# A change to a kernel

A Trainium2 kernel in Tile for eight cores. Each change is traced through the code before it is run; then its result is given, and at the end why.

## The inputs

From the reference program:

~~~python
D_MODEL = 1024
BATCH = 1
SEQ = 1024
DEPTH = 1
HEAD_DIM = 64
ATT_HEADS = 8
ATT_WIDTH = ATT_HEADS * HEAD_DIM
RWKV_HEADS = 8
RWKV_WIDTH = RWKV_HEADS * HEAD_DIM
MIX_WIDTH = ATT_WIDTH + RWKV_WIDTH
D_FF = 2816
N_DIRS = 2
DECAY_LORA = 64
ICLR_LORA = 64
GATE_LORA = 128
DILATED_PATTERNS = ((128, 1), (512, 4), (2048, 16))
ROPE_THETA = 10000.0
NORM_EPS = 1e-6
GN_EPS = 64e-5
ATT_IN = 3 * ATT_WIDTH
RWKV_IN = 3 * RWKV_WIDTH + N_DIRS * DECAY_LORA + N_DIRS * ICLR_LORA + GATE_LORA
IN_WIDTH = ATT_IN + RWKV_IN
kernel_name = "hymba_rwkv7_dilated_macaron_block"
_drawn_inputs = setup_float32
def setup_float32(seed: int = 0) -> dict:
    key = jax.random.key(0)
    keys = iter(jax.random.split(key, 40))
    def rnd(shape, scale):
        return scale * jax.random.normal(next(keys), (DEPTH,) + shape, jnp.float32)
    def gain(shape):
        return 1.0 + rnd(shape, 0.05)
    def unif(shape, lo, hi):
        return jax.random.uniform(next(keys), (DEPTH,) + shape, jnp.float32, lo, hi)
    x = jax.random.normal(next(keys), (BATCH, SEQ, D_MODEL), jnp.float32)
    return {
        "x": x,
        "ffn1_pre_g": gain((D_MODEL,)),
        "ffn1_w_gate": rnd((D_MODEL, D_FF), D_MODEL ** -0.5),
        "ffn1_w_up": rnd((D_MODEL, D_FF), D_MODEL ** -0.5),
        "ffn1_w_down": rnd((D_FF, D_MODEL), D_FF ** -0.5),
        "ffn1_post_g": gain((D_MODEL,)),
        "mix_pre_g": gain((D_MODEL,)),
        "w_in": rnd((D_MODEL, IN_WIDTH), D_MODEL ** -0.5),
        "rwkv_mu_prev": unif((RWKV_IN,), 0.0, 0.5),
        "rwkv_mu_next": unif((RWKV_IN,), 0.0, 0.5),
        "rwkv_w0": unif((N_DIRS, RWKV_WIDTH), -4.0, 1.0),
        "rwkv_w2": rnd((N_DIRS, DECAY_LORA, RWKV_WIDTH), 0.5 * DECAY_LORA ** -0.5),
        "rwkv_a0": rnd((N_DIRS, RWKV_WIDTH), 0.3),
        "rwkv_a2": rnd((N_DIRS, ICLR_LORA, RWKV_WIDTH), 0.5 * ICLR_LORA ** -0.5),
        "rwkv_g2": rnd((GATE_LORA, RWKV_WIDTH), GATE_LORA ** -0.5),
        "rwkv_k_k": 0.85 + rnd((RWKV_WIDTH,), 0.05),
        "rwkv_k_a": gain((RWKV_WIDTH,)),
        "rwkv_r_k": rnd((RWKV_HEADS, HEAD_DIM), 0.1),
        "rwkv_lnx_w": gain((RWKV_WIDTH,)),
        "rwkv_lnx_b": rnd((RWKV_WIDTH,), 0.02),
        "attn_out_g": gain((ATT_WIDTH,)),
        "w_out": rnd((MIX_WIDTH, D_MODEL), MIX_WIDTH ** -0.5),
        "mix_post_g": gain((D_MODEL,)),
        "ffn2_pre_g": gain((D_MODEL,)),
        "ffn2_w_gate": rnd((D_MODEL, D_FF), D_MODEL ** -0.5),
        "ffn2_w_up": rnd((D_MODEL, D_FF), D_MODEL ** -0.5),
        "ffn2_w_down": rnd((D_FF, D_MODEL), D_FF ** -0.5),
        "ffn2_post_g": gain((D_MODEL,)),
    }
def setup_float32(seed=0):
    import zlib
    import numpy as np
    out = dict(_drawn_inputs(seed))
    spreads = {}
    factors = {'rwkv_w2': 4.219,
     'rwkv_k_k': 123.809,
     'rwkv_k_a': 2.857,
     'rwkv_lnx_w': 3.8,
     'rwkv_lnx_b': 23.374,
     'ffn2_post_g': 3.939,
     'attn_out_g': 3.042,
     'rwkv_r_k': 4.221}
    for name, (base, spread) in spreads.items():
        noise = np.random.default_rng([zlib.crc32(name.encode()), seed]).standard_normal(out[name].shape)
        drawn = base * np.exp(spread * noise) if base else spread * noise
        out[name] = __import__('jax').numpy.asarray(drawn.astype(out[name].dtype))
    for name, factor in factors.items():
        out[name] = (out[name] * factor).astype(out[name].dtype)
    return out
def setup_inputs():
    return {k: jnp.asarray(v).astype(jnp.bfloat16) for k, v in setup_float32(0).items()}
~~~

## The kernel

This version passes the check below.

~~~python
import math
import ml_dtypes
import numpy as np
import concourse.bass as bass
from concourse import mybir
A = mybir.AluOpType
F = mybir.ActivationFunctionType
X = mybir.AxisListType.X
BF = mybir.dt.bfloat16
F32 = mybir.dt.float32
GRP = [list(range(8))]
D, FF, H, HD, S = 1024, 2816, 8, 64, 1024
ALL = ("core_a", "core_b", "hbm")
CW = math.exp(-0.5)
KAPPA = 1.194731830736173
def input_shard_spec():
    return {
        "x": (None, ("core_a", "core_b"), None),
        "ffn1_w_gate": (None, None, "hbm"),
        "ffn1_w_up": (None, None, "hbm"),
        "ffn1_w_down": (None, "hbm", None),
        "rwkv_w0": (None, None, ALL),
        "rwkv_w2": (None, None, None, ALL),
        "rwkv_a0": (None, None, ALL),
        "rwkv_a2": (None, None, None, ALL),
        "rwkv_g2": (None, None, ALL),
        "rwkv_k_k": (None, ALL),
        "rwkv_k_a": (None, ALL),
        "rwkv_r_k": (None, ALL, None),
        "rwkv_lnx_w": (None, ALL),
        "rwkv_lnx_b": (None, ALL),
        "attn_out_g": (None, ALL),
    }
def _consts():
    p = np.arange(128)
    ident = np.eye(128)
    m = np.arange(128)[None, :]
    sel_r = ((p[:, None] < 64) & (p[:, None] == m % 64)).astype(float)
    sel_k = ((p[:, None] >= 64) & (p[:, None] - 64 == m % 64)).astype(float)
    s, t = (p % 64)[:, None], np.arange(64)[None, :]
    d1 = p[:, None] >= 64
    lt = np.where(d1, s > t, s < t).astype(float)
    le = np.where(d1, s >= t, s <= t).astype(float)
    gt = np.where(d1, t > s, t < s).astype(float)
    i64 = (s == t).astype(float)
    blk = p[:, None] // 64 == m // 64
    us = [blk & op(p[:, None], m) for op in (np.less_equal, np.less, np.greater_equal, np.greater)]
    inv = 10000.0 ** (-np.arange(0, 64, 2) / 64.0)
    tok = np.arange(8)[None, :] * 128 + p[:, None]
    ang = tok[:, :, None] * inv
    cos = np.concatenate([np.cos(ang)] * 2, 2)
    sin = np.concatenate([-np.sin(ang), np.sin(ang)], 2)
    cosqk = np.stack([cos * KAPPA, cos], 2).reshape(128, 1024)
    sinqk = np.stack([sin * KAPPA, sin], 2).reshape(128, 1024)
    d = np.abs(np.arange(1920)[None, :] - 896 - p[:, None])
    cnt = (d <= 64).astype(int) + ((d % 4 == 0) & (d <= 256)) + (d % 16 == 0)
    bias = np.array([-1e30, 0.0, 6.625, 10.5])[cnt]
    parts = dict(ident=ident, sel_r=sel_r, sel_k=sel_k, i64=i64,
                 mm=np.concatenate([-lt, le], 1), mn=np.concatenate([lt, le], 1), mx=-gt,
                 u0=np.concatenate(us[0:2], 1), u1=np.concatenate(us[2:4], 1),
                 cos=cosqk, sin=sinqk, bias=bias)
    off, o = {}, 0
    for k, v in parts.items():
        off[k] = (o, o + v.shape[1])
        o += v.shape[1]
    md = np.zeros((8, 8, 128))
    for j in range(8):
        md[j, j, :] = -1.0
    return np.concatenate(list(parts.values()), 1).astype(ml_dtypes.bfloat16), off, md.reshape(8, 1024).astype(ml_dtypes.bfloat16)
def kernel(tc, ins, outs):
    nc = tc.nc
    PE, V, ACT, G, SP = nc.tensor, nc.vector, nc.scalar, nc.gpsimd, nc.sync
    out = outs[0]
    cdata, off, mdata = _consts()
    cdram = nc.inline_tensor(cdata, name="kconsts")
    mdram = nc.inline_tensor(mdata, name="kmd")
    ncon = cdata.shape[1]
    EARLY = off['cos'][0]
    from contextlib import ExitStack
    with ExitStack() as top:
        cp = top.enter_context(tc.sbuf_pool(name="cp", bufs=1))
        sp = top.enter_context(tc.sbuf_pool(name="sp", bufs=1))
        wins = ExitStack()
        wip = wins.enter_context(tc.sbuf_pool(name="win", bufs=1, side="right"))
        wps = ExitStack()
        wp1 = wps.enter_context(tc.sbuf_pool(name="wp1", bufs=1))
        xs2 = wp1.tile([128, 2, D], BF, name="xs2")
        pid = SP.partition_id()
        par = pid % 2
        for j in range(2):
            o_ = par * 128 if j == 0 else 128 - par * 128
            SP.dma_start(out=xs2[:, j, :], in_=ins["x"][0][bass.ds(o_, 128), :])
        xs = xs2[:, 0, :]
        con = cp.tile([128, EARLY], BF, name="con")
        ACT.dma_start(out=con[:, 0:128], in_=cdram[:, 0:128])
        def C(k):
            a, b = off[k]
            return con[:, a:b] if b <= EARLY else con2[:, a - EARLY:b - EARLY]
        mhalf = cp.tile([128, 8], F32, name="mhalf")
        G.memset(mhalf[:], -0.5)
        def gcol(name, eng=SP):
            b = cp.tile([128, 8], BF, name=name + "_gb")
            eng.dma_start(out=b[:], in_=ins[name][0].rearrange("(k p) -> p k", p=128))
            return b
        def grow(name, n=D, pool=cp):
            t = pool.tile([128, n], BF, name=name + "_gr")
            SP.dma_start(out=t[:], in_=ins[name][0:1, :].broadcast_to([128, n]))
            return t
        gp1 = gcol("ffn1_pre_g", ACT)
        yall = cp.tile([128, 8, 128], BF, name="yall")
        SYNC = mybir.DependencyInfo(mybir.DependencyClass.Sync, mybir.DependencyReason.DATA)
        NOSYNC = mybir.DependencyInfo(mybir.DependencyClass.NoSync, mybir.DependencyReason.DATA)
        def after(d_, trig):
            tc.add_manual_dep(d_.ins, trig.ins.name, SYNC, reason="collective first")
        def gate(trig):
            g = sp.tile([1, 1], F32, name="gate_t", bufs=4)
            m = G.memset(g[:], 0.0)
            tc.add_manual_dep(m.ins, trig.ins.name, NOSYNC, reason="behind the send")
            return m
        def rstd_of(ss):
            v = sp.tile([128, 1], F32, name="rs_v", bufs=2)
            V.scalar_tensor_tensor(v[:], ss[:, 0:1], 1e-6, ss[:, 1:2], A.add, A.add)
            r = sp.tile([128, 1], F32, name="rs_r", bufs=2)
            G.tensor_tensor(r[:], v[:], mhalf[:, 0:1], A.pow)
            return r
        HH = [slice(0, 512), slice(512, 1024)]
        def sumsq(srcs):
            ss = sp.tile([128, 2], F32, name="ss", bufs=2)
            for i in range(2):
                junk = sp.tile([128, 512], BF, name="junk", bufs=2)
                ACT.activation(junk[:], srcs[i], F.Square, scale=1.0 / 32, accum_out=ss[:, i:i + 1])
            return ss
        def transpose_in(xn, gb, psum, tag):
            hT = []
            for i in range(2):
                pt = psum.tile([128, 4, 128], BF, name="ptr", tag=tag)
                for k in range(4):
                    PE.transpose(pt[:, k, :], xn[i][:, k * 128:(k + 1) * 128], C("ident"))
                t = sp.tile([128, 4, 128], BF, name=f"hT{i}")
                V.tensor_tensor(t[:], pt[:], gb[:, 4 * i:4 * i + 4].unsqueeze(2).broadcast_to([128, 4, 128]), A.mult)
                hT.append(t)
            return lambda k: hT[k // 4][:, k % 4, :]
        def postnorm(pf, gq, src, scale, dst):
            pg = []
            for i in range(2):
                t = sp.tile([128, 512], F32, name="pn_t", bufs=2)
                V.scalar_tensor_tensor(t[:], pf[i][:], scale, gq[:, HH[i]], A.mult, A.mult)
                pg.append(t)
            r = rstd_of(sumsq([p[:] for p in pf]))
            for i in range(2):
                V.scalar_tensor_tensor(dst[i][:], pg[i][:], r[:], src[:, HH[i]], A.mult, A.add)
            def fin(keep):
                for i in range(2):
                    V.scalar_tensor_tensor(keep[:, HH[i]], pg[i][:], r[:], src[:, HH[i]], A.mult, A.add)
            return fin
        wi = wip.tile([128, 8, 3456], BF, name="wi")
        F1 = [(0, 2), (2, 3), (5, 3), (8, 3)]
        src_g = ins["ffn1_w_gate"][0].rearrange("(k p) n -> p k n", p=128)
        src_u = ins["ffn1_w_up"][0].rearrange("(k p) n -> p k n", p=128)
        src_d = ins["ffn1_w_down"][0].rearrange("(c p) n -> p c n", p=128)
        wgu = []
        for i, (f0, nf) in enumerate(F1):
            t = wp1.tile([128, 2, 8, nf * 128], BF, name=f"wgu{i}")
            wgu.append(t)
        wd1 = wp1.tile([128, 11, D], BF, name="wd1")
        win = ins["w_in"][0].rearrange("(k p) n -> p k n", p=128)
        prow = cp.tile([16, 128], BF, name="prow")
        G.memset(prow[:], 0.0)
        wbd = cp.tile([128, 2, 128], BF, name="wbd")
        G.memset(wbd[:], 0.0)
        w0r = cp.tile([1, 128], BF, name="w0r")
        g2s = cp.tile([128, 64], BF, name="g2s")
        lnw, lnb, ago = (cp.tile([128, 64], BF, name=n_) for n_ in ("lnw", "lnb", "ago"))
        gpm, gp2 = cp.tile([128, 8], BF, name="gpm"), cp.tile([128, 8], BF, name="gp2")
        gq1 = wp1.tile([128, D], BF, name="gq1")
        on128, on64 = cp.tile([128, 128], BF, name="on128"), cp.tile([64, 1], BF, name="on64")
        on1, onf = cp.tile([1, 128], BF, name="on1"), cp.tile([128, 128], F32, name="onf")
        for t in (on128, on64, on1, onf):
            G.memset(t[:], 1.0)
        row = lambda i, n=1: prow[i:i + n, :]
        row2 = lambda i: prow[i:i + 1, :].rearrange("o (a b) -> o a b", b=64)
        small = []
        for i, nm in enumerate(("rwkv_mu_prev", "rwkv_mu_next")):
            m = ins[nm][0]
            small += [(row(3 * i, 3), m[1536:1920].rearrange("(l p) -> l p", p=128)),
                      (row2(6 + i), m[0:1024].rearrange("(a n) -> a n", n=512)[:, bass.ds(pid * 64, 64)].unsqueeze(0)),
                      (prow[8 + i:9 + i, 0:64], m[bass.ds(pid * 64 + 1024, 64)].unsqueeze(0))]
        small.append((row(10), ins["rwkv_a0"][0].rearrange("d c -> (d c)").unsqueeze(0)))
        for i, v1 in enumerate((ins["rwkv_k_k"][0], ins["rwkv_k_a"][0], ins["rwkv_r_k"][0, 0])):
            small.append((row2(11 + i), v1.unsqueeze(0).broadcast_to([2, 64]).unsqueeze(0)))
        small.append((gpm[:], ins["mix_pre_g"][0].rearrange("(k p) -> p k", p=128)))
        small.append((gq1[:], ins["ffn1_post_g"][0:1, :].broadcast_to([128, D])))
        for i, nm in enumerate(("rwkv_w2", "rwkv_a2")):
            for dd in range(2):
                small.append((wbd[64 * dd:64 * dd + 64, i, 64 * dd:64 * dd + 64], ins[nm][0, dd]))
        small.append((w0r[:], ins["rwkv_w0"][0].rearrange("d c -> (d c)").unsqueeze(0)))
        small.append((g2s[:], ins["rwkv_g2"][0]))
        for t, nm in ((lnw, "rwkv_lnx_w"), (lnb, "rwkv_lnx_b"), (ago, "attn_out_g")):
            small.append((t[:], ins[nm][0:1, :].broadcast_to([128, 64])))
        small.append((con[:, 128:], cdram[:, 128:EARLY]))
        small.append((gp2[:], ins["ffn2_pre_g"][0].rearrange("(k p) -> p k", p=128)))
        def load(o_, i_, n=2):
            d_ = SP.dma_start(out=o_, in_=i_)
            for _ in range(min(n, len(small))):
                a_, b_ = small.pop(0)
                SP.dma_start(out=a_, in_=b_)
            return d_
        def load_wi(a_, b_, g=None):
            d_ = load(wi[:, :, a_:b_], win[:, :, a_:b_], 3)
            if g is not None:
                after(d_, g)
        for i, (f0, nf) in enumerate(F1):
            for u, sr in enumerate((src_g, src_u)):
                load(wgu[i][:, u], sr[:, :, f0 * 128:(f0 + nf) * 128], 0 if i < 1 else 2)
        for o in (0, 4, 8):
            n = min(4, 11 - o)
            load(wd1[:, o:o + n, :], src_d[:, o:o + n, :])
        load_wi(2560, 3456)
        load_wi(1536, 2048)
        while small:
            a_, b_ = small.pop(0)
            SP.dma_start(out=a_, in_=b_)
        fall = [wp1.tile([128, 8, 512], BF, name=f"fall{i}") for i in range(2)]
        fmine = [wp1.tile([128, 512], BF, name=f"fmine{i}") for i in range(2)]
        h1 = sp.tile([128, D], F32, name="h1")
        with tc.psum_pool(name="f1a", bufs=1) as pfp, tc.psum_pool(name="f1b", bufs=4) as ps:
            hT2 = wp1.tile([128, 8, 2, 128], BF, name="hT2")
            for j in range(2):
                ss = sp.tile([128, 1], F32, name="ss1", bufs=2)
                junk = wp1.tile([128, D], BF, name="junk1", bufs=2)
                if j == 0:
                    ACT.activation(junk[:], xs2[:, j, :], F.Square, scale=1.0 / 32, accum_out=ss[:])
                else:
                    V.tensor_tensor_reduce(junk[:], xs2[:, j, :], xs2[:, j, :], 1.0 / 1024, 0.0, A.mult, A.add, ss[:])
                V.tensor_scalar(ss[:], ss[:], 1e-6, None, A.add)
                r = sp.tile([128, 1], F32, name="rs_r", bufs=2)
                G.tensor_tensor(r[:], ss[:], mhalf[:, 0:1], A.pow)
                xn = wp1.tile([128, D], BF, name="xn1", bufs=2)
                V.tensor_scalar(xn[:], xs2[:, j, :], r[:], None, A.mult)
                pt = ps.tile([128, 8, 128], BF, name="ptr", tag="gu")
                for k in range(8):
                    PE.transpose(pt[:, k, :], xn[:, k * 128:(k + 1) * 128], C("ident"))
                V.tensor_tensor(hT2[:, :, j, :], pt[:], gp1[:].unsqueeze(2).broadcast_to([128, 8, 128]), A.mult)
            aT = wp1.tile([128, 11, 256], BF, name="aT1")
            for i, (f0, nf) in enumerate(F1):
                for j in range(nf):
                    gu = ps.tile([128, 2, 256], F32, name="gu")
                    for u in range(2):
                        for k in range(8):
                            PE.matmul(gu[:, u, :], wgu[i][:, u, k, j * 128:(j + 1) * 128], hT2[:, k].rearrange("p a b -> p (a b)"),
                                      start=(k == 0), stop=(k == 7))
                    sl = wp1.tile([128, 256], BF, name="sl", bufs=2)
                    ACT.activation(sl[:], gu[:, 0], F.Silu)
                    V.tensor_tensor(aT[:, f0 + j, :], sl[:], gu[:, 1], A.mult)
            pf2 = [[pfp.tile([128, 512], F32, name=f"pf{j}{i}") for i in range(2)] for j in range(2)]
            def down(j, hh, last=True):
                for c in range(11):
                    PE.matmul(pf2[j][hh][:], aT[:, c, 128 * j:128 * j + 128],
                              wd1[:, c, hh * 512:(hh + 1) * 512], start=(c == 0), stop=(c == 10 and last))
            pp = PE.partition_id()
            ptn = (pp // 2) * 2 + (1 - pp % 2)
            with tc.collective(replica_groups=GRP, shared_outs=[f_[:] for f_ in fall], sems=2) as cc:
                for hh in range(2):
                    down(1, hh)
                    if hh == 0:
                        ACT.activation(fmine[hh][:], pf2[1][hh][:], F.Copy)
                    else:
                        V.tensor_copy(fmine[hh][:], pf2[1][hh][:])
                    cc.remote_dma_broadcast_einops(fall[hh][:], fmine[hh][:], remote_sem=cc.sems[hh], repeat="R p f -> S p R f")
                g1 = gate(cc.last_trigger)
                for hh in range(2):
                    cc.wait_inc(cc.sems[hh], 16, acquire=[fall[hh][:]])
            for hh in range(2):
                down(0, hh, False)
            for hh in range(2):
                PE.matmul(pf2[0][hh][:], C("ident"), fall[hh][:, bass.ds(ptn, 1), :].rearrange("p a b -> p (a b)"), start=False, stop=True)
            for o in (2048, 0, 512, 1024):
                load_wi(o, o + 512, g1)
            pcp = ps.tile([128, 16], BF, name="pcp", tag="gu")
            PE.transpose(pcp[:], prow[:], con[0:16, 0:16])
            pcol, pcb, cen = cp.tile([128, 16], F32, name="pcol"), cp.tile([128, 16], BF, name="pcb"), cp.tile([128, 5], F32, name="cen")
            ACT.activation(pcol[:], pcp[:], F.Copy)
            ACT.activation(pcb[:], pcp[:], F.Copy)
            G.tensor_tensor(cen[:, 0:3], pcol[:, 0:3], pcol[:, 3:6], A.add)
            G.tensor_tensor(cen[:, 3:5], pcol[:, 6:10:2], pcol[:, 7:10:2], A.add)
            G.tensor_scalar(cen[:], cen[:], -1.0, 1.0, A.mult, A.add)
            a0c, kkc, kac = (pcol[:, i:i + 1] for i in range(10, 13))
            omka = cp.tile([128, 1], F32, name="omka")
            G.tensor_scalar(omka[:], kac, -1.0, 1.0, A.mult, A.add)
            dum = sp.tile([1, 1], F32, name="dum")
            hb = [sp.tile([128, 512], BF, name=f"hb{i}") for i in range(2)]
            keep = postnorm(pf2[0], gq1, xs, 0.5, hb)
        wps.close()
        exs = ExitStack()
        ex = exs.enter_context(tc.sbuf_pool(name="ex", bufs=1, reuse_waits="tile"))
        con2 = ex.tile([128, ncon - EARLY], BF, name="con2")
        mdt = ex.tile([8, 1024], BF, name="mdt")
        everyR = ex.tile([128, 8, 192], BF, name="everyR")
        everyA = ex.tile([128, 8, 196], BF, name="everyA")
        lall = ex.tile([128, 8, 3, 130], BF, name="lall")
        mineR = wip.tile([128, 8, 192], BF, name="mineR")
        mineA = wip.tile([128, 8, 196], BF, name="mineA")
        lm = wip.tile([128, 3, 130], BF, name="lm")
        lt_ = wip.tile([128, 384], BF, name="lt_")
        G.memset(lm[:], 0.0)
        qT, kT = ex.tile([128, 1024], BF, name="qT"), ex.tile([128, 1024], BF, name="kT")
        for t in (qT, kT):
            G.memset(t[64:128, :], 0.0)
        G.memset(kT[64:72, :], 1.0)
        G.memset(mineA[:, :, 192:196], 1.0)
        HF = [slice(0, 64), slice(64, 128)]
        v3 = lambda ap: ap.rearrange("p (a b) -> p a b", b=128)
        c16 = lambda ap: ap.rearrange("p (c t) -> p c t", t=64)
        cs = lambda c: slice(64 * c, 64 * c + 64)
        hs = lambda h: slice(512 * h, 512 * h + 512)
        bc = lambda k, n: C(k).unsqueeze(1).broadcast_to([128, n, off[k][1] - off[k][0]])
        def E(name, shape=(128, 1024), dt=BF):
            return ex.tile(list(shape), dt, name=name, tag=dict(tmp="th", kka="kx", prod="sqk").get(name, name))
        with tc.psum_pool(name="zps", bufs=7) as zp, tc.psum_pool(name="zpt", bufs=1) as zpt:
            hT = transpose_in(hb, gpm, zp, "zt")
            rz = rstd_of(sumsq([t[:] for t in hb]))
            ACT.activation(dum[:], rz[0:1, :], F.Sigmoid)
            keep(h1)
            def zcols(o, n):
                zt = zp.tile([128, 512], F32, name="zt")
                for k in range(8):
                    PE.matmul(zt[:, 0:n], hT(k), wi[:, k, o:o + n], start=(k == 0), stop=(k == 7))
                return zt
            zt = zcols(3072, 384)
            ACT.activation(lt_[:], zt[:, 0:384], F.Copy, scale=rz[:])
            zl = zpt.tile([128, 3, 128], BF, name="zl")
            for l in range(3):
                PE.transpose(zl[:, l, :], lt_[:, 128 * l:128 * l + 128], C("ident"))
            for l in range(3):
                ACT.activation(lm[:, l, 1:129], zl[:, l, :], F.Copy, scale=cen[:, l:l + 1])
            for l in range(3):
                V.scalar_tensor_tensor(lm[:, l, 2:130], zl[:, l, :], pcol[:, l:l + 1], lm[:, l, 2:130], A.mult, A.add)
                V.scalar_tensor_tensor(lm[:, l, 0:128], zl[:, l, :], pcol[:, 3 + l:4 + l], lm[:, l, 0:128], A.mult, A.add)
            def zout(o, dst, on_act):
                zt = zcols(o, 512)
                z3 = zt[:].rearrange("p (c d) -> p c d", d=64)
                if on_act:
                    ACT.activation(dst, z3, F.Copy, scale=rz[:])
                else:
                    V.tensor_scalar(dst, z3, rz[:], None, A.mult)
            with tc.collective(replica_groups=GRP, shared_outs=[everyR[:], lall[:], everyA[:]], sems=3) as cc:
                r1, r2, r3 = cc.sems
                cc.remote_dma_broadcast_einops(lall[:].rearrange("p r l f -> p r (l f)"), lm[:].rearrange("p l f -> p (l f)"),
                                               remote_sem=r2, repeat="R p f -> S p R f")
                for j, o in ((0, 1536), (2, 2560), (1, 2048)):
                    zout(o, mineR[:, :, 64 * j:64 * j + 64], j % 2 == 0)
                cc.remote_dma_broadcast_einops(everyR[:], mineR[:], remote_sem=r1, rearrange="R p S f -> S p R f")
                g1 = gate(cc.last_trigger)
                after(SP.dma_start(out=con2[:], in_=cdram[:, EARLY:]), g1)
                after(SP.dma_start(out=mdt[:], in_=mdram[:, :]), g1)
                dkr, dv = E("dkr", (128, 2, 3, 128)), E("dv", (64, 3, 64))
                for j, (rk, v_) in enumerate(((pcol[:, 6:7], pcol[0:64, 8:9]), (pcol[:, 7:8], pcol[0:64, 9:10]), (cen[:, 3:4], cen[0:64, 4:5]))):
                    V.tensor_scalar(dkr[:, 0, j], C("sel_k"), rk, None, A.mult)
                    V.tensor_scalar(dkr[:, 1, j], C("sel_r"), rk, None, A.mult)
                    V.tensor_scalar(dv[:, j], C("i64")[0:64], v_, None, A.mult)
                zout(0, mineA[:, :, 0:64], False)
                cc.wait_inc(r2, 16, acquire=[lall[:]])
                cc.wait_inc(r1, 16, acquire=[everyR[:]])
                ZU = lambda shape=(128, 512), dt=F32: zp.tile(list(shape), dt, name="zt")
                tc.no_sync_barrier()
                V.tensor_tensor(lall[:, 1:8, :, 1], lall[:, 1:8, :, 1], lall[:, 0:7, :, 129], A.add)
                V.tensor_tensor(lall[:, 0:7, :, 128], lall[:, 0:7, :, 128], lall[:, 1:8, :, 0], A.add)
                th, sgd = E("th"), E("sgd")
                ACT.activation(v3(th[:]), lall[:, :, 0, 1:129], F.Tanh)
                sgw = E("sgw", (128, 8, 128))
                for hh in range(2):
                    pl = ZU((128, 4, 128))
                    PE.matmul(pl[:], on1[:], w0r[:].unsqueeze(1).broadcast_to([1, 4, 128]), start=True, stop=False)
                    for i in range(4):
                        PE.matmul(pl[:, i, :], th[:, 512 * hh + 128 * i:512 * hh + 128 * i + 128], wbd[:, 0, :], start=False, stop=(i == 3))
                    ACT.activation(sgw[:, 4 * hh:4 * hh + 4, :], pl[:], F.Sigmoid)
                aa = E("aa")
                for hh in range(2):
                    pl = ZU()
                    PE.matmul(pl[:], wbd[:, 1, :], lall[:, 4 * hh:4 * hh + 4, 1, 1:129], start=True, stop=True)
                    ACT.activation(aa[:, hs(hh)], pl[:], F.Sigmoid, bias=a0c)
                ACT.activation(v3(sgd[:]), lall[:, :, 2, 1:129], F.Sigmoid)
                EI, Ei, EX = E("EI"), E("Ei"), E("EX")
                pd = []
                for q in range(4):
                    pl = ZU((128, 2, 2, 128))
                    for i in range(2):
                        for dd in range(2):
                            PE.matmul(pl[HF[dd], i].rearrange("p a b -> p (a b)"), sgw[:, 2 * q + i, HF[dd]], C("u%d" % dd), start=True, stop=True)
                    ACT.activation(v3(EX[:])[:, 2 * q:2 * q + 2], pl[:, :, 1], F.Exp, scale=-CW)
                    pd.append(pl)
                zrk, zv = E("zrk", (128, 1026)), E("zv", (64, 1026))
                for t in (zrk, zv):
                    G.memset(t[:, 0:1], 0.0)
                    G.memset(t[:, 1025:1026], 0.0)
                pt = ZU((128, 1024), BF)
                for i in range(8):
                    PE.transpose(pt[:, 128 * i:128 * i + 128], everyR[:, i, 0:128], C("ident"))
                V.tensor_copy(zrk[:, 1:1025], pt[:])
                pt = ZU((64, 1024), BF)
                for i in range(8):
                    PE.transpose(pt[:, 128 * i:128 * i + 128], everyR[:, i, 128:192], C("ident"))
                V.tensor_copy(zv[:, 1:1025], pt[:])
                TAPS = ((0, 0), (2, 1), (1, 2))
                K2, R2, sqk = E("K2"), E("R2"), E("sqk")
                for hh in range(2):
                    pk = ZU()
                    for i, j in TAPS:
                        PE.matmul(pk[:], dkr[:, 0, j], zrk[:, 512 * hh + (0, 2, 1)[j]:512 * hh + (0, 2, 1)[j] + 512], start=(j == 0), stop=(j == 2))
                    V.tensor_copy(K2[:, hs(hh)], pk[:])
                    ACT.activation(sqk[:, hs(hh)], pk[:], F.Square, scale=kkc)
                kx = E("kx")
                kxi = V.tensor_scalar(kx[:], K2[:], kkc, None, A.mult)
                for hh in range(2):
                    pk = ZU()
                    for i, j in TAPS:
                        PE.matmul(pk[:], dkr[:, 1, j], zrk[:, 512 * hh + (0, 2, 1)[j]:512 * hh + (0, 2, 1)[j] + 512], start=(j == 0), stop=(j == 2))
                    ACT.activation(R2[:, hs(hh)], pk[:], F.Copy)
                pss = ZU((128, 8))
                for i in range(8):
                    PE.matmul(pss[:, i:i + 1], sqk[0:64, 128 * i:128 * i + 128], on64[:], start=True, stop=True)
                ssm = E("ssm", (128, 8), F32)
                V.tensor_scalar(ssm[:], pss[:], 1e-24, None, A.max)
                for q, pl in enumerate(pd):
                    ACT.activation(v3(EI[:])[:, 2 * q:2 * q + 2], pl[:, :, 0], F.Exp, scale=-CW)
                    ACT.activation(v3(Ei[:])[:, 2 * q:2 * q + 2], pl[:, :, 0], F.Exp, scale=CW)
                DC = E("DC", (128, 16), F32)
                V.tensor_copy(DC[0:64], c16(EI[0:64])[:, :, 63])
                V.tensor_copy(DC[64:128], c16(EI[64:128])[:, :, 0])
                zout(512, mineA[:, :, 64:128], True)
                rdg = E("rdg", (128, 8, 128))
                rinv = []
                for hh in range(2):
                    q4 = slice(4 * hh, 4 * hh + 4)
                    G.tensor_tensor(ssm[:, q4], ssm[:, q4], mhalf[:, q4], A.pow)
                    V.tensor_tensor(rdg[:, q4], bc("ident", 4), ssm[:, q4].unsqueeze(2).broadcast_to([128, 4, 128]), A.mult)
                    pl = ZU()
                    PE.matmul(pl[:], on128[:], rdg[:, q4, :], start=True, stop=True)
                    rinv.append(pl)
                kk, kka, kd, tmp = E("kk"), E("kka"), E("kd"), E("tmp")
                AR = E("AR", (128, 16, 2, 64))
                be, ka = E("be"), E("ka")
                G.tensor_scalar(tmp[:], aa[:], kac, omka[:], A.mult, A.add)
                for hh in range(2):
                    V.tensor_tensor(kk[:, hs(hh)], kx[:, hs(hh)], rinv[hh][:], A.mult)
                V.tensor_tensor(kka[:], kk[:], aa[:], A.mult)
                V.tensor_tensor(AR[:, :, 0, :], c16(kk[:]), c16(EX[:]), A.mult)
                V.tensor_tensor(be[:], kka[:], Ei[:], A.mult)
                V.tensor_tensor(AR[:, :, 1, :], c16(R2[:]), c16(EI[:]), A.mult)
                V.tensor_tensor(kd[:], K2[:], tmp[:], A.mult)
                V.tensor_tensor(ka[:], kd[:], Ei[:], A.mult)
                prod = E("prod")
                G.tensor_tensor(prod[:], R2[:], kd[:], A.mult)
                zout(1024, mineA[:, :, 128:192], False)
                cc.remote_dma_broadcast_einops(everyA[:], mineA[:], remote_sem=r3, rearrange="R p S f -> S p R f")
                trig = gate(cc.last_trigger)
                cc.wait_inc(r3, 16, acquire=[everyA[:]])
        wins.close()
        pre = top.enter_context(tc.sbuf_pool(name="pre", bufs=1, side="right", reuse_waits="tile"))
        G2 = [(0, 4), (4, 4), (8, 4), (12, 4), (16, 6)]
        s2g = ins["ffn2_w_gate"][0].rearrange("(k p) n -> p k n", p=128)
        s2u = ins["ffn2_w_up"][0].rearrange("(k p) n -> p k n", p=128)
        s2d = ins["ffn2_w_down"][0].rearrange("(c p) n -> p c n", p=128)
        gqm, gq2 = grow("mix_post_g", pool=pre), grow("ffn2_post_g", pool=pre)
        wo = pre.tile([128, 8, D], BF, name="wo_t")
        for s_ in range(2):
            d_ = SP.dma_start(out=wo[64 * s_:64 * s_ + 64], in_=ins["w_out"][0][512 * s_:512 * s_ + 512, :].rearrange(
                "(c d) n -> d c n", d=64))
            after(d_, trig)
        w2 = []
        def load_gu(i, pool, trig):
            f0, nf = G2[i]
            t = pool.tile([128, 2, 8, nf * 128], BF, name=f"w2gu{i}")
            for u, sr in enumerate((s2g, s2u)):
                after(SP.dma_start(out=t[:, u], in_=sr[:, :, f0 * 128:(f0 + nf) * 128]), trig)
            w2.append(t)
        NPRE = 1
        for i in range(NPRE):
            load_gu(i, pre, trig)
        with ExitStack() as mx:
            bp = mx.enter_context(tc.sbuf_pool(name="bp", bufs=1, reuse_waits="tile"))
            pu = mx.enter_context(tc.psum_pool(name="pu", bufs=4))
            pa = mx.enter_context(tc.psum_pool(name="pa", bufs=2))
            py = mx.enter_context(tc.psum_pool(name="py", bufs=1))
            TAG = dict(
                       lg="t2", osq="t1", WU="Nr", base="Xb", ysq="Kt", Ys="t3", oa="t3",  rdg="f", prod="f", aa="g",
                       X0="X", X1="X", X2="X", X3="X", X4="X", X5="X", Y1="Y", Y2="Y", Y3="Y", Y4="Y",
                       Rc="R", R1="R", R2i="R", R3="R", R4="R", R5="R")
            def B(name, shape=(128, 1024), dt=BF):
                t = TAG.get(name, name)
                return bp.tile(list(shape), dt, name=name, tag=t, bufs=2 if t in "XYR" else 1)
            def U(shape=(128, 512), dt=F32):
                return pu.tile(list(shape), dt, name="u", tag="u")
            def PA(shape=(128, 512), dt=F32):
                return pa.tile(list(shape), dt, name="pa", tag="pa")
            def mm(o, l, r, start=True, stop=True):
                PE.matmul(o, l, r, start=start, stop=stop)
            def each(fn, per, evac):
                nb = 512 // per
                for b in range(16 // nb):
                    pw = U((128, nb, per))
                    for c in range(nb):
                        for dd in range(2):
                            fn(pw[HF[dd], c, :], HF[dd], b * nb + c)
                    evac(pw, slice(b * nb, (b + 1) * nb))
            o_b = off["bias"][0] - EARLY
            junk2 = B("junk2", (128, 512))
            nm, nm2 = B("nm", (128, 8), F32), B("nm2", (128, 2, 8), F32)
            P = B("P", (128, 8, 1024))
            max_todo = [(a_, b_) for a_ in range(8) for b_ in range(2)]
            exp_todo = [(a_, b_) for b_ in range(2) for a_ in range(8)]
            def att_max(n):
                for _ in range(n):
                    qt, hh = max_todo.pop(0)
                    s_ps = PA()
                    PE.matmul(s_ps[:], qT[:, 128 * qt:128 * qt + 128], kT[:, hs(hh)], start=True, stop=True)
                    y0 = o_b + 896 - 128 * qt + 512 * hh
                    V.tensor_tensor_reduce(junk2[:], s_ps[:], con2[:, y0:y0 + 512], 1.0, -1e30, A.add, A.max,
                                           nm2[:, hh, qt:qt + 1])
                if not max_todo:
                    V.tensor_tensor(nm[:], nm2[:, 0], nm2[:, 1], A.max)
                    nmb = B("nmb", (128, 8))
                    V.tensor_copy(nmb[:], nm[:])
                    pm = PA((8, 128), BF)
                    PE.transpose(pm[:], nmb[:], C("ident"))
                    V.tensor_tensor(v3(qT[64:72]), pm[:].unsqueeze(1).broadcast_to([8, 8, 128]), v3(mdt[:]), A.mult)
            def att_exp(n):
                for _ in range(min(n, len(exp_todo))):
                    kt, hh = exp_todo.pop(0)
                    sT = PA()
                    y0 = o_b + 896 - 128 * kt + 512 * hh
                    PE.matmul(sT[:], C("ident"), con2[:, y0:y0 + 512], start=True, stop=False)
                    PE.matmul(sT[:], kT[:, 128 * kt:128 * kt + 128], qT[:, hs(hh)], start=False, stop=True)
                    ACT.activation(P[:, kt, hs(hh)], sT[:], F.Exp, scale=0.125 / KAPPA)
            fl = lambda ap: ap.rearrange("p u t -> p (u t)")
            MT, NT, Nr = B("MT", (128, 16, 128)), B("NT", (128, 16, 128)), B("Nr", (128, 16, 128))
            each(lambda o, p, c: mm(o, be[p, cs(c)], fl(AR[p, c])), 128,
                 lambda pw, s_: V.tensor_tensor(MT[:, s_, :], pw[:], bc("mm", 4), A.mult))
            xi = []
            Xn = B("X0", (128, 16, 64))
            each(lambda o, p, c: mm(o, AR[p, c, 0, :], be[p, cs(c)]), 64,
                 lambda pw, s_: xi.append(V.tensor_tensor(Xn[:, s_, :], pw[:], bc("mx", 8), A.mult)))
            def evn(pw, s_):
                ACT.activation(Nr[:, s_, :], pw[:], F.Copy)
                G.tensor_tensor(NT[:, s_, :], Nr[:, s_, :], bc("mn", 4), A.mult)
            each(lambda o, p, c: mm(o, ka[p, cs(c)], fl(AR[p, c])), 128, evn)
            qk4 = everyA[:, :, 0:128].rearrange("p r (u f) -> p r u f", f=32)
            t1, t2 = B("t1"), B("t2")
            t1i = V.tensor_tensor(v3(t1[:]), everyA[:, :, 0:128], v3(C("cos")), A.mult)
            tc.add_manual_dep(t1i.ins, xi[-1].ins.name, NOSYNC, reason="rwkv first")
            t24 = t2[:].rearrange("p (r u f) -> p r u f", u=4, f=32)
            sn4 = C("sin").rearrange("p (r u f) -> p r u f", u=4, f=32)
            for e in range(2):
                G.tensor_tensor(t24[:, :, e::2, :], qk4[:, :, 1 - e::2, :], sn4[:, :, e::2, :], A.mult)
            V.tensor_tensor(t1[:], t1[:], t2[:], A.add)
            for u, dst in enumerate((qT, kT)):
                pt = PA((64, 1024), BF)
                for i in range(8):
                    PE.transpose(pt[:, 128 * i:128 * i + 128], t1[:, 128 * i + 64 * u:128 * i + 64 * u + 64], C("ident"))
                if u:
                    ACT.activation(dst[0:64], pt[:], F.Copy)
                else:
                    V.tensor_copy(dst[0:64], pt[:])
            Vt, vtk = B("Vt", (128, 16, 64)), B("vtk", (128, 8, 64))
            for b in range(2):
                pw = U((128, 8, 64))
                for c in range(8):
                    for dd in range(2):
                        for j in range(3):
                            o = 64 * (8 * b + c) + (0, 2, 1)[j]
                            mm(pw[HF[dd], c, :], zv[:, o:o + 64], dv[:, j], j == 0, j == 2)
                ACT.activation(Vt[:, 8 * b:8 * b + 8], pw[:], F.Copy)
                att_max(1)
            pw = U((128, 8, 64))
            for i in range(8):
                for j in range(3):
                    o = 128 * i + (0, 2, 1)[j]
                    mm(pw[:, i, :], zv[:, o:o + 128], dv[:, j], j == 0, j == 2)
            ACT.activation(vtk[:], pw[:], F.Copy)
            def tok(src, dst, dve):
                pw = U((128, 16, 64), BF)
                for c in range(16):
                    for dd in range(2):
                        PE.transpose(pw[HF[dd], c, :], src(HF[dd], c), C("i64")[HF[dd]])
                if dve:
                    V.tensor_copy(dst, pw[:])
                else:
                    ACT.activation(dst, pw[:], F.Copy)
            AZ, Bt, Kt = B("AZ", (128, 16, 2, 64)), B("Bt", (128, 16, 64)), B("Kt", (128, 16, 64))
            tok(lambda p, c: AR[p, c, 0, :], AZ[:, :, 0, :], True)
            att_max(2)
            tok(lambda p, c: be[p, cs(c)], Bt[:], False)
            att_max(2)
            tok(lambda p, c: ka[p, cs(c)], Kt[:], True)
            b8 = lambda ap: ap.unsqueeze(2).broadcast_to([128, 8, 64])
            f8 = lambda ap: ap.unsqueeze(1).broadcast_to([128, 8, 64])
            pg_ = PA((128, 8, 64))
            for i in range(8):
                PE.matmul(pg_[:, i, :], sgd[:, 128 * i:128 * i + 128], g2s[:], start=True, stop=True)
            gate = B("gate", (128, 8, 64))
            ACT.activation(gate[:], pg_[:], F.Copy)
            pb_ = PA((128, 8))
            for i in range(8):
                PE.matmul(pb_[:, i:i + 1], prod[:, 128 * i:128 * i + 128], pcb[:, 13:14], start=True, stop=True)
            bon = B("bon", (128, 8), F32)
            V.tensor_scalar(bon[:], pb_[:], 0.5, None, A.mult)
            base, lg = B("base", (128, 8, 64), F32), B("lg", (128, 8, 64), F32)
            G.tensor_tensor(base[:], vtk[:], b8(bon[:]), A.mult)
            G.tensor_tensor(base[:], base[:], f8(lnb[:]), A.add)
            G.tensor_tensor(base[:], base[:], gate[:], A.mult)
            G.tensor_tensor(lg[:], gate[:], f8(lnw[:]), A.mult)
            ymine = B("ymine", (128, 8, 128))
            Ys, ysq, st = B("Ys", (128, 8, 64), F32), B("ysq", (128, 8, 64), F32), B("st", (128, 4, 8), F32)
            def group_norm(g):
                yp = Yp[g]
                q4 = slice(4 * g, 4 * g + 4)
                s0, s1, s2, s3 = (st[:, i, q4] for i in range(4))
                ys, yq = Ys[:, q4], ysq[:, q4]
                b4 = lambda ap: ap.unsqueeze(2).broadcast_to([128, 4, 64])
                if g == 0:
                    pick, ys_, b4_ = (lambda t: t[:, 2:6]), ys, b4(s2)
                else:
                    x2 = lambda ap: ap.rearrange("p (x a) d -> p x a d", a=2)
                    pick, ys_, b4_ = (lambda t: x2(t)[:, 0::3]), x2(ys), x2(b4(s2))
                ACT.activation(yq, yp[:], F.Square, scale=0.125)
                V.tensor_reduce(s0, yp[:], X, A.add)
                V.tensor_scalar(s0, s0, 1.0 / 64, None, A.mult)
                V.tensor_reduce(s1, yq, X, A.add)
                V.tensor_tensor(s3, s0, s0, A.mult)
                V.tensor_tensor(s1, s1, s3, A.subtract)
                V.tensor_scalar(s1, s1, 0.0, 64e-5, A.max, A.add)
                G.tensor_tensor(s2, s1, mhalf[:, q4], A.pow)
                V.tensor_tensor(ys, yp[:], b4(s0), A.subtract)
                V.tensor_tensor(ys_, ys_, pick(lg[:]), A.mult)
                V.tensor_tensor(ys_, ys_, b4_, A.mult)
                V.tensor_tensor(pick(ymine[:, :, 64:128]), ys_, pick(base[:]), A.add)
            Rc = B("Rc", (128, 16, 64))
            V.tensor_tensor(Rc[:], MT[:, :, 0:64], bc("i64", 16), A.add)
            Yap, Xap = (lambda p, c: MT[p, c, 0:64]), (lambda p, c: Xn[p, c, :])
            for i in range(1, 6):
                X2 = B(f"X{i}", (128, 16, 64))
                each(lambda o, p, c: mm(o, Yap(p, c), Xap(p, c)), 64,
                     lambda pw, s_: ACT.activation(X2[:, s_, :], pw[:], F.Copy))
                if i < 5:
                    Y2 = B(f"Y{i}", (128, 16, 64))
                    each(lambda o, p, c: mm(o, Xap(p, c), Yap(p, c)), 64,
                         lambda pw, s_: ACT.activation(Y2[:, s_, :], pw[:], F.Copy))
                    Yap = lambda p, c, Y2=Y2: Y2[p, c, :]
                Xap = lambda p, c, X2=X2: X2[p, c, :]
                Rn = B("R2i" if i == 2 else f"R{i}", (128, 16, 64))
                each(lambda o, p, c: mm(o, Xap(p, c), Rc[p, c, :]), 64,
                     lambda pw, s_: V.tensor_tensor(Rn[:, s_, :], pw[:], Rc[:, s_, :], A.add))
                Rc = Rn
                att_max(2)
            each(lambda o, p, c: mm(o, NT[p, c, 0:64], Vt[p, c, :]), 64,
                 lambda pw, s_: ACT.activation(AZ[:, s_, 1, :], pw[:], F.Copy, scale=-1.0))
            att_exp(2)
            WU = B("WU", (128, 16, 2, 64))
            each(lambda o, p, c: mm(o, Rc[p, c, :], fl(AZ[p, c])), 128,
                 lambda pw, s_: ACT.activation(WU[:, s_].rearrange("p c u t -> p c (u t)"), pw[:], F.Copy))
            att_exp(2)
            PT, Q = B("PT", (128, 16, 64)), B("Q", (128, 16, 64), F32)
            each(lambda o, p, c: mm(o, WU[p, c, 0, :], Bt[p, c, :]), 64,
                 lambda pw, s_: V.tensor_tensor(PT[:, s_, :], bc("i64", 8), pw[:], A.subtract))
            def qf(o, p, c):
                mm(o, Kt[p, c, :], Vt[p, c, :], True, False)
                mm(o, Bt[p, c, :], WU[p, c, 1, :], False, True)
            each(qf, 64, lambda pw, s_: V.tensor_tensor(Q[:, s_, :], pw[:], DC[:, s_].unsqueeze(2).broadcast_to([128, 8, 64]), A.mult))
            att_exp(2)
            GT = B("GT", (128, 16, 64))
            each(lambda o, p, c: mm(o, WU[p, c, 0, :], MT[p, c, 64:128]), 64,
                 lambda pw, s_: V.tensor_tensor(GT[:, s_, :], AR[:, s_, 1, :], pw[:], A.subtract))
            Sa = B("Sa", (128, 16, 64))
            V.memset(Sa[0:64, 0, :], 0.0)
            V.memset(Sa[64:128, 15, :], 0.0)
            Yp = [py.tile([128, 4, 64], F32, name=f"Yp{i}") for i in range(2)]
            def yout(c):
                j = c // 2
                pos = (0, j - 2) if 2 <= j < 6 else (1, j if j < 2 else j - 4)
                o = Yp[pos[0]][64 * (c % 2):64 * (c % 2) + 64, pos[1], :]
                mm(o, NT[:, c, 64:128], Vt[:, c, :], True, False)
                mm(o, MT[:, c, 64:128], WU[:, c, 1, :], False, False)
                mm(o, GT[:, c, :], Sa[:, c, :], False, True)
            oa, osq = B("oa", (128, 8, 64), F32), B("osq", (128, 8, 64), F32)
            rd, st2 = B("rd", (128, 8), F32), B("st2", (128, 2, 8), F32)
            def att_out(b):
                po = PA((128, 4, 65))
                for j in range(4):
                    qt = 4 * b + j
                    for kt in range(8):
                        PE.matmul(po[:, j, :], P[:, kt, 128 * qt:128 * qt + 128], everyA[:, kt, 128:193], start=(kt == 0), stop=(kt == 7))
                V.reciprocal(rd[:, 4 * b:4 * b + 4], po[:, :, 64])
                V.tensor_tensor(oa[:, 4 * b:4 * b + 4, :], po[:, :, 0:64],
                                rd[:, 4 * b:4 * b + 4].unsqueeze(2).broadcast_to([128, 4, 64]), A.mult)
                q4 = slice(4 * b, 4 * b + 4)
                s0, s1 = st2[:, 0, q4], st2[:, 1, q4]
                ACT.activation(osq[:, q4], oa[:, q4], F.Square)
                V.tensor_reduce(s0, osq[:, q4], X, A.add)
                V.tensor_scalar(s0, s0, 1.0 / 64, 1e-6, A.mult, A.add)
                G.tensor_tensor(s1, s0, mhalf[:, q4], A.pow)
                V.tensor_tensor(oa[:, q4], oa[:, q4], ago[:].unsqueeze(1).broadcast_to([128, 4, 64]), A.mult)
                V.tensor_tensor(ymine[:, q4, 0:64], oa[:, q4], s1.unsqueeze(2).broadcast_to([128, 4, 64]), A.mult)
            for i in range(15):
                for dd in range(2):
                    p, c, n = (HF[0], i, i + 1) if dd == 0 else (HF[1], 15 - i, 14 - i)
                    pc = U((128, 64))
                    mm(pc[p, :], PT[p, c, :], Sa[p, c, :])
                    V.scalar_tensor_tensor(Sa[p, n, :], pc[p, :], DC[p, c:c + 1], Q[p, c, :], A.mult, A.add)
                if i >= 7:
                    yout(i + 1 if i < 14 else 15)
                    yout(14 - i)
                if i == 11:
                    group_norm(0)
                att_exp(1)
                if i in (5, 13):
                    att_out(i // 8)
            group_norm(1)
            with tc.collective(replica_groups=GRP, shared_outs=[yall[:]], sems=1) as cc:
                (r1,) = cc.sems
                cc.remote_dma_broadcast_einops(yall[:], ymine[:], remote_sem=r1, rearrange="R p S f -> S p R f")
                trig = cc.last_trigger
                cc.wait_inc(r1, 16, acquire=[yall[:]])
        exs.close()
        with tc.sbuf_pool(name="wp2", bufs=1, reuse_waits="tile") as wp2:
            for i in range(NPRE, len(G2)):
                load_gu(i, wp2, trig)
            wd2 = wp2.tile([128, 22, D], BF, name="wd2")
            for hh in range(2):
                for o in range(0, 22, 11):
                    after(SP.dma_start(out=wd2[:, o:o + 11, HH[hh]], in_=s2d[:, o:o + 11, HH[hh]]), trig)
            h2 = sp.tile([128, D], F32, name="h2")
            with tc.psum_pool(name="ops", bufs=1) as op:
                yT = []
                for i in range(2):
                    pt = op.tile([128, 4, 128], BF, name=f"pty{i}")
                    for c in range(4):
                        PE.transpose(pt[:, c, :], yall[:, 4 * i + c, :], C("ident"))
                    t = sp.tile([128, 4, 128], BF, name=f"hT{i}")
                    if i:
                        V.tensor_copy(t[:], pt[:])
                    else:
                        ACT.activation(t[:], pt[:], F.Copy)
                    yT.append(t)
                po = [op.tile([128, 512], F32, name=f"po{i}") for i in range(2)]
                for hh in range(2):
                    for c in range(8):
                        PE.matmul(po[hh][:], yT[c // 4][:, c % 4, :], wo[:, c, hs(hh)], start=(c == 0), stop=(c == 7))
                hb = [sp.tile([128, 512], BF, name=f"hb{i}") for i in range(2)]
                keep = postnorm(po, gqm, h1, 1.0, hb)
            with tc.psum_pool(name="f2a", bufs=1) as pfp, tc.psum_pool(name="f2b", bufs=4) as ps:
                hT = transpose_in(hb, gp2, ps, "gu")
                r = rstd_of(sumsq([t[:] for t in hb]))
                ACT.activation(dum[:], r[0:1, :], F.Silu)
                keep(h2)
                rdf = wp2.tile([128, 128], F32, name="rdf")
                V.tensor_scalar(rdf[:], C("ident"), r[:], None, A.mult)
                rbc = wp2.tile([128, 128], F32, name="rbc")
                aT = wp2.tile([128, 22, 128], BF, name="aT2")
                for i, (f0, nf) in enumerate(G2):
                    for j in range(0, nf, 2):
                        gu = ps.tile([128, 2, 2, 128], F32, name="gu")
                        for u in range(2):
                            for jj in range(2):
                                for k in range(8):
                                    PE.matmul(gu[:, u, jj, :], w2[i][:, u, k, (j + jj) * 128:(j + jj + 1) * 128], hT(k),
                                              start=(k == 0), stop=(k == 7))
                        if i + j == 0:
                            pr = ps.tile([128, 128], F32, name="pr", tag="gu")
                            PE.matmul(pr[:], onf[:], rdf[:], start=True, stop=True)
                            V.tensor_copy(rbc[:], pr[:])
                        gn = wp2.tile([128, 2, 2, 128], F32, name="gn", bufs=2)
                        V.tensor_tensor(gn[:], gu[:], rbc[:].unsqueeze(1).unsqueeze(1).broadcast_to([128, 2, 2, 128]), A.mult)
                        sl = wp2.tile([128, 2, 128], BF, name="sl2", bufs=2)
                        ACT.activation(sl[:], gn[:, 0], F.Silu)
                        G.tensor_tensor(aT[:, f0 + j:f0 + j + 2, :], sl[:], gn[:, 1], A.mult)
                pf = [pfp.tile([128, 512], F32, name=f"pf{i}") for i in range(2)]
                for hh in range(2):
                    for c in range(22):
                        PE.matmul(pf[hh][:], aT[:, c, :], wd2[:, c, hs(hh)], start=(c == 0), stop=(c == 21))
                ob = [sp.tile([128, 512], BF, name=f"hb{i}") for i in range(2)]
                postnorm(pf, gq2, h2, 0.5, ob)
        with tc.sbuf_pool(name="fin", bufs=1) as fp:
            oall = [fp.tile([128, 8, 512], BF, name=f"oall{i}") for i in range(2)]
            with tc.collective(replica_groups=GRP, shared_outs=[o[:] for o in oall], sems=2) as cc:
                for i in range(2):
                    cc.remote_dma_broadcast_einops(oall[i][:], ob[i][:], remote_sem=cc.sems[i], repeat="R p f -> S p R f")
                for i in range(2):
                    cc.wait_inc(cc.sems[i], 16, acquire=[oall[i][:]])
            for i in range(2):
                SP.dma_start(out=out[0].rearrange("(r p) n -> p r n", p=128)[:, :, hs(i)], in_=oall[i][:])
~~~

## The check

Each version is built for the chip and then run in the instruction-level simulator with its race detector on. The run must end, and the outputs must be finite and agree with the reference within bounds. A version can fail by a data race, a semaphore race, a deadlock, NaN or inf, wrong values, a read of memory that it has not written, or a refusal by the build. The simulator fills memory that was never written with NaN and refuses most reads of bytes that still belong to an earlier tile. Tile gives a tile its slot at its first write; tiles of one tag take their slots in the order in which the code first writes them, while other ready work may be reordered; a deadlock over slots is found when the kernel is built. The race detector takes semaphore waits and drains, with what follows from them, as order. Queue order serves between TensorE's matmuls and transposes, except in the row-tile case below; on another engine it does not order a compute instruction's write after an earlier compute instruction's read, whatever the distance. It also counts as data races, when nothing orders them, two engines on one PSUM bank and 32-partition quadrant, reads included; two matmuls from different row tiles of one tiling mode into one bank and quadrant; and two Pool instructions in which different Q7 cores both read or both write the same 16 partitions, the cores being counted from each operand's start partition. A wait on an engine's compute instruction covers its earlier compute instructions. Most reads of SBUF or PSUM bytes last written under another tensor's name are refused, padding included.

## Change 1, to the kernel above

~~~diff
--- before.py
+++ after.py
@@ -3,6 +3,8 @@
 import numpy as np
 import concourse.bass as bass
 from concourse import mybir
+from concourse.libnrt import PhysicalAddress, logical_to_physical_core_id
+from concourse.replica_groups import get_dma_mask_from_physical
 A = mybir.AluOpType
 F = mybir.ActivationFunctionType
 X = mybir.AxisListType.X
@@ -13,6 +15,13 @@
 ALL = ("core_a", "core_b", "hbm")
 CW = math.exp(-0.5)
 KAPPA = 1.194731830736173
+def _route(arm, src, dst):
+    base = arm.logical - arm.logical % 8
+    ps, pd = (logical_to_physical_core_id(base + r) for r in (src, dst))
+    pa = PhysicalAddress.from_phys(pd)
+    return dict(pid=pa.pnc, routing_id=pa.rid, dma_engine_mask=get_dma_mask_from_physical(ps, pd))
+def _engines(arm, src, dst):
+    return _route(arm, src, dst)["dma_engine_mask"].bit_count()
 def input_shard_spec():
     return {
         "x": (None, ("core_a", "core_b"), None),
@@ -782,9 +791,12 @@
         with tc.sbuf_pool(name="fin", bufs=1) as fp:
             oall = [fp.tile([128, 8, 512], BF, name=f"oall{i}") for i in range(2)]
             with tc.collective(replica_groups=GRP, shared_outs=[o[:] for o in oall], sems=2) as cc:
-                for i in range(2):
-                    cc.remote_dma_broadcast_einops(oall[i][:], ob[i][:], remote_sem=cc.sems[i], repeat="R p f -> S p R f")
-                for i in range(2):
-                    cc.wait_inc(cc.sems[i], 16, acquire=[oall[i][:]])
+                for arm in tc.SwitchCoreId([mybir.EngineType.Pool], n=128):
+                    me = arm.logical % 8
+                    for i in range(2):
+                        cc.remote_dma(oall[i][:, me, :], ob[i][:], remote_sem=cc.sems[i], **_route(arm, me, 0))
+                    if me == 0:
+                        for i in range(2):
+                            cc.wait_inc(cc.sems[i], sum(_engines(arm, r, 0) for r in range(8)), acquire=[oall[i][:]])
             for i in range(2):
                 SP.dma_start(out=out[0].rearrange("(r p) n -> p r n", p=128)[:, :, hs(i)], in_=oall[i][:])
~~~

### Trace

1. The hunks in order.
 - Imports: `PhysicalAddress`, `logical_to_physical_core_id` and `get_dma_mask_from_physical` arrive. No buffer is touched.
 - Helpers: `_route` gives `pid`, `routing_id` and `dma_engine_mask` for a source and destination rank. `_engines` gives the number of bits in that mask.
 - Tail: two broadcasts of `ob[i]` into `oall[i]` and two `wait_inc(cc.sems[i], 16, ...)` are replaced by `for arm in tc.SwitchCoreId([mybir.EngineType.Pool], n=128)`. Each arm sends `ob[i]` to rank 0 at `oall[i][:, me, :]`, and the waits are issued only under `if me == 0`. The two `SP.dma_start` lines that read all of `oall[i]` are unchanged and stand outside the switch.

2. Names and indices. `me = arm.logical % 8` gives 0 to 7. In `_route`, `base = arm.logical - arm.logical % 8`; for logical 0 it is 0, for 5 it is 0, for 13 it is 8, and for 127 it is 120. So `base + 0` is the rank 0 of the same group of eight. The names come from module imports at the top, and `arm` is passed in by every caller. The printed lines leave no unbound name. The insides of the imported functions are not shown.

3. Shapes of the send. `ob[i]` is `[128, 512]` bf16, 1024 bytes per partition. `oall[i]` is `[128, 8, 512]`, so `oall[i][:, me, :]` is `[128, 512]` at byte `1024 * me`. For `me` = 0 it covers bytes 0 to 1023, for 3 bytes 3072 to 4095, for 7 bytes 7168 to 8191. The eight senders are disjoint and fill the 8192 bytes of the tile on rank 0. The dtypes agree. Both ends are in SBUF and DMA reaches both.

4. Are the senders' data ready? `ob[i]` is written by `postnorm(pf, gq2, h2, 0.5, ob)` through `V.scalar_tensor_tensor(dst[i][:], ...)`. It lives in `sp`, which stays open to the end of the kernel, so closing `wp2` does not release it. Tile records the read in the remote DMA against that write. This closes by the tracked dependency on `ob[i]`.

5. Semaphore counts on rank 0. The passing code has eight senders and waits for 16, which is two increments per sender. The new wait is `sum(_engines(arm, r, 0) for r in range(8))`. If each mask has two bits, the sum is 8 × 2 = 16, equal to the old constant. If a mask has another width, the sum follows it, since the same `_route` gives the mask to the sender and the count to the waiter. The two halves use different semaphores, `cc.sems[0]` and `cc.sems[1]`, so one half cannot fill the other's count. That a direct remote DMA adds one per engine in the mask is not in the printed lines; it is the evident intent.

6. Rank 0 after its wait. Both waits carry `acquire=[oall[i][:]]`. The SP reads of `oall[i]` follow, with all eight slices landed. On rank 0, `out` receives rows r × 128 + p from slice r, as before. This core looks right.

7. Rank 1 by hand. `me` = 1, so the arm issues two remote DMAs. Their destination is `oall[i][:, 1, :]` in rank 0's SBUF, because the route is `_route(arm, me, 0)`. The test `me == 0` is false, so no `wait_inc` is issued. Who writes rank 1's own `oall[i]`? Rank 0 sends with `_route(arm, 0, 0)`, to itself. Rank 5 sends with `_route(arm, 5, 0)`, and rank 7 with `_route(arm, 7, 0)`. No call has a destination other than 0. So the 8192 bytes of each `oall` tile on rank 1 receive nothing, and the same holds for ranks 2 to 7.

8. Does rank 1 read them? The line `SP.dma_start(out=out[0].rearrange("(r p) n -> p r n", p=128)[:, :, hs(i)], in_=oall[i][:])` is outside both `if me == 0` and the switch. SP runs it on every core. Rank 1 therefore reads 128 × 8 × 512 elements twice, from a tile with no write on that core. At the build this stays hidden, since for Tile the tile has a first write and a slot.

9. What do those bytes hold on rank 1? `fin` opens after `wp2` has closed, with the same `cp` and `sp` below it on the left side. `wp2` held `w2gu1` to `w2gu4`, `wd2` and others. `w2gu1` alone has 2 × 8 × 512 × 2 = 16384 bytes per partition, and the two `oall` tiles need 2 × 8192 = 16384. With the usual placement the new tiles lie over written weight bytes, last written under another tensor's name, so the read is refused. Were any of the bytes never written, they would be NaN. Either way the read is of memory that the tile never received.

10. Could this be a race first? The earlier `wp2` accesses are finished before `fin` takes its space, by the release dependencies that Tile makes, and no remote write lands on rank 1. The SP read there has no concurrent writer. On rank 0 the acquire orders the arrivals before the reads. No race appears ahead of the bad read.

11. Could it hang? Rank 0 waits for sends that all eight ranks issue unconditionally. Ranks 1 to 7 issue no `wait_inc` in their arms. Whether the collective demands a wait in every arm, or accepts a switch on Pool inside it, is not visible, and the Trainium skill does not say. No cycle follows from the printed lines.

12. Space is unchanged: `fin` still holds 16 KiB per partition and no new tile is made.

13. Weighing. Rank 0 is sound if the engine count matches the increments. The fault on ranks 1 to 7 is certain on any schedule: they read two whole `oall` tiles which only rank 0 receives. The forecast is a refused read of stale bytes at the final store. A pass would require that the final reads of the other cores are not executed or not examined, and no printed line says so.

Verdict before the run: it reads memory that it has not written, or goes out of bounds (chance of passing: 10 in 100).

### Result

The version read memory that it had not written, or went out of bounds.

~~~text
concourse.bass_interp.WorkerFailure: Worker process crashed during simulation: 2 (exit code 1), 4 (exit code 1), 5 (exit code 1), 6 (exit code 1), 7 (exit code 1), 8 (exit code 1)
Worker 2 raised RuntimeError: Attempt to read data for sbuf tensor oall0_3033 (id: 228) accessed memory that's potentially conflicting with
- w2gu1_2436 (line 482, id: 170)
(The other workers' errors are in this exception's `raised`, and on stderr.)
~~~

## Trying a fix

Steps 7 to 9 found this fault. Worker 2 reads `oall0_3033` over bytes last written as `w2gu1_2436`, since only rank 0 receives `oall`. A repair can confine the store to rank 0's arm; only Pool branches there, so Pool issues it.

~~~diff
--- before.py
+++ after.py
@@ -799,4 +799,4 @@
                         for i in range(2):
                             cc.wait_inc(cc.sems[i], sum(_engines(arm, r, 0) for r in range(8)), acquire=[oall[i][:]])
-            for i in range(2):
-                SP.dma_start(out=out[0].rearrange("(r p) n -> p r n", p=128)[:, :, hs(i)], in_=oall[i][:])
+                        for i in range(2):
+                            G.dma_start(out=out[0].rearrange("(r p) n -> p r n", p=128)[:, :, hs(i)], in_=oall[i][:])
~~~

Ranks 1 to 7 no longer read `oall`, and rank 0's stores wait for its arm's counts, so the refused read is gone. Both of rank 0's sends precede its stores on Pool, so no wait cycle follows. The main risk is that `out` now stays unwritten on seven cores; if the check examines it there, values are wrong or NaN. A smaller risk is an ordinary DMA inside a switch arm within a collective. Chance of passing: 56 in 100.

The patched version passed the check.

The pass shows that the check accepts the stores from rank 0 alone, issued by Pool inside the arm, with `out` left unwritten by the tail on ranks 1 to 7; the patched version was not run on a chip. The patch cures the fault and keeps the sends to rank 0. It gives up the SP queue for these stores. That each mask bit gives one increment is consistent with the run but not shown by the printed lines.

## Why change 1 failed

The deciding rule comes from the check: most reads of SBUF or PSUM bytes last written under another tensor's name are refused, the stores' reads of `oall` here among them. A declared count does not keep the seven other cores from the stores: a dependent after the join waits for the largest total over the arms, and the join pads the other arms up to it, which supplies no data. Before the change, the `repeat=` broadcast pushed every slice to every core. By the code, a chip would store old weight bytes into those cores' `out` (not run). Whether that `out` is private or shared is not printed.

The trace in hindsight. Steps 7 and 8 decided it, and they hold. Step 9 rested on "the usual placement", which the message settles. Step 5 rested on one increment per engine in the mask, which the printed lines do not show. Step 11 left open whether a switch on Pool inside the collective, with waits in one arm only, is accepted; the patched version keeps that form and passes, so in the simulator it neither hangs nor is refused. Step 13 allowed for a pass if the other cores' final reads are not executed; the patched version takes them out.

To carry over. When an all-to-all broadcast is narrowed to sends toward one core, list every later read of the receive buffer and check that each core that runs it has received, or has itself written, the bytes that it reads; a declared count, padded at the join, does not put data into the other cores' tiles.
